# A change to a kernel

A Trainium2 kernel in Tile. Each change is traced through the code before it is run; then its result is given, and at the end why.

## The inputs

From the reference program:

~~~python
D_MODEL = 1024
BATCH = 1
SEQ = 256
DEPTH = 2
MLA_HEADS = 8
MLA_Q_RANK = 256
MLA_KV_RANK = 128
MLA_NOPE = 64
MLA_ROPE = 32
MLA_V = 64
MOBA_HEADS = 8
MOBA_HEAD_DIM = 64
MOBA_BLOCK = 256
MOBA_TOPK = 3
MOBA_Q_CHUNK = 32
RET_HEADS = 4
RET_QK_DIM = 64
RET_V_DIM = 128
RET_CHUNK = 128
RET_THETA = 10000.0
ROPE_THETA = 500000.0
PARTIAL_ROPE_DIV = 4
ATTN_Q_BLOCK = 128
D_FF = 4 * D_MODEL
NORM_EPS = 1e-6
GN_EPS = 1e-5
NEG_INF = -1e30
MOBA_W = MOBA_HEADS * MOBA_HEAD_DIM
RET_QK_W = RET_HEADS * RET_QK_DIM
RET_V_W = RET_HEADS * RET_V_DIM
MLA_OUT_W = MLA_HEADS * MLA_V
IN_SPLIT_SIZES = (MLA_Q_RANK, MLA_KV_RANK, MLA_ROPE,
                  MOBA_W, MOBA_W, MOBA_W,
                  RET_QK_W, RET_QK_W, RET_V_W, RET_V_W,
                  D_MODEL, D_MODEL, D_MODEL)
IN_COLS = sum(IN_SPLIT_SIZES)
IN_SPLIT_IDX = tuple(int(i) for i in np.cumsum(IN_SPLIT_SIZES)[:-1])
GRID_W = 64
PLE_DIM = 256
EPS = 1e-6
GLA_HEADS = 4
GLA_DK = 128
GLA_DV = 256
def setup_inputs(seed=0):
    out = dict(first_inputs(seed))
    for name, value in second_inputs(seed + 1).items():
        if name != "x":
            out[name + "_2"] = value
    return out
def setup_inputs(seed=0):
    import zlib
    import numpy as np
    out = dict(_drawn_inputs(seed))
    spreads = {}
    factors = {'mla_q_norm': 8.0,
     'mla_kv_norm': 5.047,
     'ret_gn_w': 3.911,
     'ret_gn_b': 3.734,
     'g_q_norm_2': 8.0,
     'g_k_norm_2': 8.0}
    for name, (base, spread) in spreads.items():
        noise = np.random.default_rng([zlib.crc32(name.encode()), seed]).standard_normal(out[name].shape)
        drawn = base * np.exp(spread * noise) if base else spread * noise
        out[name] = __import__('jax').numpy.asarray(drawn.astype(out[name].dtype))
    for name, factor in factors.items():
        out[name] = (out[name] * factor).astype(out[name].dtype)
    return out
~~~

## The kernel

This version passes the check below. Parts that the changes do not touch are left out, as marked.

~~~python
import math
import numpy as np
import concourse.bass as bass
import concourse.tile as tile
from concourse import mybir
F32 = mybir.dt.float32
F32R = mybir.dt.float32r
BF16 = mybir.dt.bfloat16
I32 = mybir.dt.int32
AF = mybir.ActivationFunctionType
ALU = mybir.AluOpType
AX = mybir.AxisListType
P = 128
D = 1024
NT = 2
SEQ = 256
EPS = 1e-6
RS = -0.5 * D**0.5
GN_EPS = 1e-5
NB = dict(wst=4, whi=16, wlo=16, F=10, A=8, N=6, row=3, aT=5, half=2)
NEG = -1e30
FFN = 2816
_C = {}
# ... lines 24 to 42 left out
NCONST = _off
# ... lines 44 to 46 left out
    def put(name, a):
        o, w = _C[name]
        out[:, o : o + w] = np.asarray(a, f).reshape(P, w)
# ... lines 50 to 55 left out
    def tables(dim, theta):
        e = (np.arange(0, dim, 2, dtype=f) / f(dim)).astype(f)
        inv = f(1.0) / np.power(np.float64(theta), e.astype(np.float64)).astype(f)
        ang = np.arange(SEQ, dtype=f)[:, None] * inv[None, :]
        return np.cos(ang), np.sin(ang)
    def by_token(a):
        return a.reshape(NT, P, -1).transpose(1, 0, 2)
# ... lines 63 to 82 left out
    def __new__(cls, both):
        self = super().__new__(cls, (both[:, :, 0], both[:, :, 1]))
        self.both = both
        return self
class _Chunk:
    def __init__(self, feed, key, w, K, cols, k0, per, reads):
        self.feed, self.key, self.w, self.K, self.cols, self.k0, self.per = feed, key, w, K, cols, k0, per
        self.width = sum(n for _, n in cols)
        self.ops = [None] * K
        self.left = [reads * min(per, K - u) for u in range(0, K, per)]
    def __getitem__(self, k):
        while self.ops[k] is None:
            self.feed.split_next()
        return self.ops[k]
    def read(self, k):
        u = k // self.per
        self.left[u] -= 1
        if not self.left[u]:
            self.feed.freed += 2 if self.per > 1 or self.width > 512 else 1
class _Feat:
    def __init__(self, chunk, f):
        self.chunk, self.f, self.K = chunk, f, chunk.K
    def __getitem__(self, k):
        ((h, l),) = self.chunk[k]
        return h[:, self.f : self.f + P], l[:, self.f : self.f + P]
    def read(self, k):
        self.chunk.read(k)
class _Feed:
    def __init__(self, net, specs):
        self.net = net
        self.chunks = [_Chunk(self, (w.tensor.name, w.offset, K, tuple(cols), k0), w, K, cols, k0, per, reads) for w, K, cols, k0, per, reads in specs]
        units = [(c, u) for c in self.chunks for u in range(0, c.K, c.per)]
        self.to_load, self.to_split, self.loaded = units[::-1], units[::-1], []
        self.chunks.reverse()
        self.free, self.freed, self.marks = NB["whi"], 0, []
    def take(self, key):
        c = self.chunks.pop()
        assert c.key == key, (c.key, key)
        return c
    def load_next(self):
        if self.to_load:
            c, k = self.to_load.pop()
            self.loaded.append(self.net.load(c.w, c.k0 + k, min(c.per, c.K - k), c.cols))
    def split_next(self):
        if not self.loaded:
            self.load_next()
        c, k = self.to_split.pop()
        ops = self.net.split_w(self.loaded.pop(0))
        c.ops[k : k + len(ops)] = ops
        self.free -= sum(len(o) for o in ops) if c.width > 512 else min(2, len(ops))
        while len(self.loaded) < NB["wst"] and self.to_load:
            self.load_next()
    def pump(self):
        if self.to_split and self.free >= 2:
            self.split_next()
    def step(self):
        self.free, self.freed = self.free + self.freed, 0
        self.marks = self.marks[-1:] + [self.net.traced()]
    def mark(self):
        return self.marks[0] if self.marks else self.net.traced()
class _Net:
    def __init__(self, tc, ctx, a):
        self.tc, self.nc, self.a = tc, tc.nc, a
        self.marks = []
        pool = lambda name, **kw: ctx.enter_context(tc.tile_pool(name=name, bufs=1, **kw))
        self.cp = pool("const")
        self.wp = pool("weights")
        self.ap = pool("acts")
        self.sp = pool("small")
# ... lines 152 to 157 left out
        self.q = self.nc.sync
    def nm(self, s):
        self.n += 1
        return f"{self.part}_{s}_{self.n}"
    def page(self, shape, dt=F32, name="pg"):
        tag = name if name in NB else self.stream
        return self.ap.tile(shape, dt, tag=tag, name=self.nm(name), bufs=NB[tag])
    def small(self, shape, name="sm"):
        return self.sp.tile(shape, F32, tag="sm" + self.stream, name=self.nm(name), bufs=16)
    def acc(self, name="acc"):
        return self.ps.tile([P, 512], F32, tag="acc", name=self.nm(name), bufs=3)
    def psum(self, tag, shape=(P, 512)):
        return self.ps.tile(list(shape), F32, tag=tag, name=self.nm(tag), bufs={"s": 2, "tr": 2, "o": 1}[tag])
    def load(self, w, k0, nk, cols):
        w3 = w.rearrange("(k p) n -> p k n", p=P)
        st = self.wp.tile([P, nk, sum(n for _, n in cols)], F32, tag="wst", name=self.nm("wst"), bufs=NB["wst"])
        o = 0
        for c0, n in cols:
            self.nc.sync.dma_start(st[:, :, o : o + n], w3[:, k0 : k0 + nk, c0 : c0 + n])
            o += n
        return st
    @property
    def stream(self):
        return self._stream
    @stream.setter
    def stream(self, s):
        self._stream = s
        self.marks.append((len(self.tc.nc.cur_bb.bb.instructions), s))
    def traced(self):
        return len(self.tc.nc.cur_bb.bb.instructions)
    def behind(self, ins, end):
        traced = self.tc.nc.cur_bb.bb.instructions
        for start, stream in reversed(self.marks):
            if stream in "NF" and start < end:
                for i in reversed(traced[start:end]):
                    if i.engine == ins.ins.engine:
                        dep = mybir.DependencyInfo(mybir.DependencyClass.NoSync, mybir.DependencyReason.DATA)
                        self.tc.add_manual_dep(ins.ins, i.name, dep, reason="weights")
                        return
            end = min(end, start)
# ... lines 198 to 200 left out
        nk, width = st.shape[1:]
# ... lines 202 to 216 left out
    def chunk(self, w, K, cols, k0=0):
        return self.feed.take((w.tensor.name, w.offset, K, tuple(cols), k0))
    def mm(self, ps, lhs, ws, start=True, stop=True, piece=0, mid={}):
        nc = self.nc
        self.feed.step()
        n = len(lhs)
        for k in range(n):
# ... lines 224 to 231 left out
            if k % 2 or n == 1:
                self.feed.pump()
    def chunk_w(self, w, K, c0, width=256, k0=0):
        c = self.chunk(w, K, [(c0, width)], k0)
        return [_Feat(c, f) for f in range(0, width, P)]
    def mm_w(self, ps, ws, xw):
        nc = self.nc
        self.feed.step()
        n = ws.K
        for k in range(n):
            nc.tensor.matmul(ps, ws[k][0], xw[k], start=k == 0, stop=False)
        for k in range(n):
            nc.tensor.matmul(ps[:, :SEQ], ws[k][1], xw[k][:, :SEQ], start=False, stop=k == n - 1)
            ws.read(k)
            if k % 2:
                self.feed.pump()
    def sum_w(self, y, ps, scale=1.0):
        s = self.page([P, SEQ], name="half")
        self.nc.scalar.activation(s, ps[:, SEQ:], AF.Copy, scale=scale)
        if scale == 1.0:
            self.nc.vector.tensor_tensor(y, ps[:, :SEQ], s, op=ALU.add)
        else:
            self.nc.vector.scalar_tensor_tensor(y, ps[:, :SEQ], scale, s, op0=ALU.mult, op1=ALU.add)
    @staticmethod
    def kw(hl):
        return [x.both[:, j].rearrange("p u t i -> p (u t i)") for x in hl for j in range(x.both.shape[1])]
    def split_T(self, src, hl, t, scale=1.0):
        nc = self.nc
        o = 0
        for hi, lo in hl:
            m = hi.shape[1]
            tr = self.psum("tr")
            for j in range(m):
                nc.tensor.transpose(tr[:, j * P : (j + 1) * P], src[:, o + j * P : o + (j + 1) * P], self.ident)
            o += m * P
            x = tr[:, : m * P].rearrange("p (k i) -> p k i", k=m)
            nc.scalar.activation(hi[:, :, t], x, AF.Copy, scale=scale)
            if scale == 1.0:
                nc.vector.tensor_tensor(lo[:, :, t], x, hi[:, :, t].bitcast(F32), op=ALU.subtract)
            else:
                nc.vector.scalar_tensor_tensor(lo[:, :, t], x, scale, hi[:, :, t].bitcast(F32), op0=ALU.mult, op1=ALU.subtract)
    def aT(self, nk=8):
        res = []
        for k in range(0, nk, 4):
            m = min(4, nk - k)
            x = self.ap.tile([P, m, 2, NT, P], F32R, tag="aT", name=self.nm("aT"), bufs=NB["aT"])
            res.append(_Parts(x))
        return res
    @staticmethod
    def ks(hl, t):
        return [(hi[:, j, t], lo[:, j, t]) for hi, lo in hl for j in range(hi.shape[1])]
    def copy(self, out, in_, eng=None, scale=1.0):
        if eng is None:
            self.flip ^= 1
            eng = "v" if self.flip else "s"
        if eng == "v":
            self.nc.vector.tensor_copy(out, in_)
        else:
            self.nc.scalar.activation(out, in_, AF.Copy, scale=scale)
    def rsqrt(self, m, n):
        nc = self.nc
        r0 = self.small([P, n])
        nc.gpsimd.tensor_tensor(r0, m, self.mhalf[:, :n], op=ALU.pow)
        b = self.small([P, n])
        if n == 1:
            nc.vector.scalar_tensor_tensor(b, r0, m, r0, op0=ALU.mult, op1=ALU.mult)
        else:
            nc.vector.tensor_tensor(b, r0, r0, op=ALU.mult)
            nc.vector.tensor_tensor(b, b, m, op=ALU.mult)
        r = self.small([P, n])
        nc.vector.scalar_tensor_tensor(r, b, -3.0, r0, op0=ALU.add, op1=ALU.mult)
        return r
    def mean_eps(self, ss, width, m2=None):
        n = ss.shape[-1]
        m = self.small([P, n])
        e = EPS
        if m2 is not None:
            e = self.small([P, 1])
            self.nc.gpsimd.tensor_scalar(e, m2, EPS, None, op0=ALU.mult)
        self.nc.gpsimd.tensor_scalar(m, ss, 1.0 / width, e, op0=ALU.mult, op1=ALU.add)
        return m
    def square(self, x, acc):
        n = x.shape[-1]
        j = self.ap.tile([P, 512], BF16, tag="junk", name=self.nm("junk"), bufs=1)
        return self.nc.scalar.activation(j[:, :n], x, AF.Square, accum_out=acc)
    def sumsq(self, halves, eps=EPS):
        ss = self.row_sums(halves)
        m = self.small([P, 1])
        self.nc.vector.tensor_scalar(m, ss[:, 0:1], ss[:, 1:2], D * eps, op0=ALU.add, op1=ALU.add)
        return m
    def rstd(self, halves, eps=EPS):
        return self.rsqrt(self.sumsq(halves, eps), 1)
    def fetch(self, out, in_, queued=True):
        n = self.traced()
        ins = self.q.dma_start(out, in_)
        if queued:
            self.behind(ins, n)
    def bcast(self, ap2, row, width, queued=True):
        g = self.ap.tile([P, width], F32, tag="g", name=self.nm("g"), bufs=2) if width == D else self.page([P, width], name="row")
        self.fetch(g, bass.AP(tensor=ap2.tensor, offset=ap2.offset + row * width, ap=[[0, P], [1, width]]), queued)
        return g
    def halves(self, x):
        return [x[:, :512], x[:, 512:]]
    def norm_of(self, ap2, row):
        nc = self.nc
        g = self.bcast(ap2, row, D)
        hl = self.aT()
        def fill(t):
            x = self.X[t]
            r = self.rstd(self.halves(x))
            for n in range(2):
                y = self.page([P, 512])
                s = slice(n * 512, n * 512 + 512)
                nc.vector.scalar_tensor_tensor(y, x[:, s], r, g[:, s], op0=ALU.mult, op1=ALU.mult)
                self.split_T(y, hl[n : n + 1], t, RS)
        return hl, fill
    def gain_of(self, ap2, row, queue=None):
        nc = self.nc
        g = self.sp.tile([P, 8], F32, tag="gT", name=self.nm("gT"), bufs=2)
        (queue or nc.scalar).dma_start(g, bass.AP(tensor=ap2.tensor, offset=ap2.offset + row * D, ap=[[1, P], [P, 8]]))
        hl = self.aT()
        def fill(t, halves=None):
            for n, x in enumerate(halves or self.halves(self.X[t])):
                hi, lo = hl[n]
                tr = self.psum("tr")
                for j in range(4):
                    nc.tensor.transpose(tr[:, j * P : (j + 1) * P], x[:, j * P : (j + 1) * P], self.ident)
                for j in range(4):
                    y, gj = tr[:, j * P : (j + 1) * P], g[:, n * 4 + j : n * 4 + j + 1]
                    nc.scalar.activation(hi[:, j, t], y, AF.Copy, scale=gj)
                    nc.vector.scalar_tensor_tensor(lo[:, j, t], y, gj, hi[:, j, t].bitcast(F32), op0=ALU.mult, op1=ALU.subtract)
        return hl, fill
    def row_sums(self, halves, late=False):
        ss = self.small([P, 2])
        for i, x in enumerate(halves):
            ins = self.square(x, ss[:, i : i + 1])
            if late:
                self.tc.keep_in_program_order(ins)
        return ss
    def row_factors(self, t, z=None, late=False):
        p = self.nc.gpsimd
        x = self.sp.tile([P, 4], F32, tag="rows", name=self.nm("rows"), bufs=4)
        m, one = x[:, 0:1], None
        ss = self.row_sums(self.halves(self.X[t]), late)
        p.tensor_tensor(m, ss[:, 0:1], ss[:, 1:2], op=ALU.add)
        p.tensor_scalar(m, m, 1.0 / D, EPS, op0=ALU.mult, op1=ALU.add)
        if z:
            one = self.power(m, -0.5)
            e = self.small([P, 1])
            p.tensor_scalar(e, m, EPS, None, op0=ALU.mult)
            sz = self.row_sums(z)
            p.tensor_tensor(m, sz[:, 0:1], sz[:, 1:2], op=ALU.add)
            p.tensor_scalar(m, m, 1.0 / D, e, op0=ALU.mult, op1=ALU.add)
        q = self.power(m, 1.0)
        for i, f in ((1, -0.5), (2, -0.25), (3, 0.125)):
            p.tensor_scalar(x[:, i : i + 1], q, f, None, op0=ALU.mult)
        return [x[:, i : i + 1] for i in range(4)] + [one]
    def power(self, m, f):
        p = self.nc.gpsimd
        r0, b = self.small([P, 1]), self.small([P, 1])
        p.tensor_tensor(r0, m, self.mhalf[:, :1], op=ALU.pow)
        p.tensor_tensor(b, r0, r0, op=ALU.mult)
        p.tensor_tensor(b, b, m, op=ALU.mult)
        p.tensor_scalar(b, b, -3.0, f, op0=ALU.add, op1=ALU.mult)
        p.tensor_tensor(b, b, r0, op=ALU.mult)
        return b
    def steps(self, part, stream, gen):
        def run():
            was = self.part, self.stream
            self.part, self.stream = part, stream
            next(gen, None)
            self.part, self.stream = was
        return run
    def later(self, f, *args):
        def g():
            yield f(*args)
        return self.steps(self.part, self.stream, g())
# ... lines 409 to 421 left out
    def scaled(self, x, c, s, r):
        for i, y in enumerate((c, s)):
            self.nc.gpsimd.tensor_scalar(x[:, i], y, r, None, op0=ALU.mult)
        return x[:, 0], x[:, 1]
# ... lines 426 to 465 left out
    def branch_ks(self, outs):
        hl = self.aT(4)
        for t in range(NT):
            self.split_T(outs[t], hl, t)
        return [self.ks(hl, t) for t in range(NT)]
    def gated(self, w_gate, g0, xk, w_b, ok, merged, first, last=None, step=lambda: None, step2=lambda: None, half=(0.5, 0.5)):
        nc = self.nc
        late = lambda: None
        for n in range(2):
# ... lines 475 to 484 left out
            for t in range(NT):
# ... lines 486 to 491 left out
                if first:
                    m = self.page([P, 512])
                    merged.append(m)
                    nc.vector.scalar_tensor_tensor(m, th, 1.0, pb, op0=ALU.add, op1=ALU.mult)
                else:
                    m = merged[n * NT + t]
                    nc.vector.scalar_tensor_tensor(th, th, 1.0, pb, op0=ALU.add, op1=ALU.mult)
                    nc.vector.tensor_tensor(m, m, th, op=ALU.add)
                if last is not None:
                    late = self.later(self.split_T, m, last[n : n + 1], t, 0.5)
        return late
    def split(self, x, hi, lo, scale=1.0):
        nc = self.nc
        x4 = x.rearrange("p (k t i) -> p k t i", t=NT, i=P)
        nc.scalar.activation(hi, x4, AF.Copy, scale=scale)
        if scale == 1.0:
            nc.vector.tensor_tensor(lo, x4, hi.bitcast(F32), op=ALU.subtract)
        else:
            nc.vector.scalar_tensor_tensor(lo, x4, scale, hi.bitcast(F32), op0=ALU.mult, op1=ALU.subtract)
    def setup(self, consts):
        nc = self.nc
        self.mhalf = self.cp.tile([P, 16], F32, name="mhalf")
        nc.gpsimd.memset(self.mhalf, -0.5)
        self.X = [self.cp.tile([P, D], F32, name=f"X{t}") for t in range(NT)]
        self.load_x(0)
        self.ident = self.cp.tile([P, P], F32, name="ident")
        self.consts = consts
        self.cst = {}
    def warm_up(self):
        self.zeros = self.page([P, 512], BF16, name="row")
        self.nc.vector.memset(self.zeros, 0.0)
        j = self.small([P, 1])
        self.nc.scalar.activation(j, self.zeros[:, :1], AF.Square)
        self.nc.scalar.dma_start(self.ident, self.consts[:, :P])
    def idle(self, n):
        ps = self.psum("o")
        for i in range(n):
            self.tc.keep_in_program_order(self.nc.tensor.matmul(ps, self.zeros[:, :P], self.zeros, start=True, stop=True))
    def load_x(self, t):
        for h in range(2):
            s = slice(h * 512, h * 512 + 512)
            self.nc.sync.dma_start(self.X[t][:, s], self.a["x"][0, t * P : (t + 1) * P, s])
    def load_tables(self):
        o0, o1 = _C["neg"][0], _C["decay"][0]
        c = self.cp.tile([P, o1 - o0], F32, name="consts")
        self.nc.sync.dma_start(c, self.consts[:, o0:o1])
        self.cst = {n: c[:, o - o0 : o - o0 + w] for n, (o, w) in _C.items() if o0 <= o < o1}
    def tables(self):
        nc = self.nc
        self.ident_b = self.cp.tile([P, P], BF16, name="ident_b")
        self.tc.keep_in_program_order(nc.vector.tensor_copy(self.ident_b, self.ident))
        self.neg_b = self.cp.tile([P, P], BF16, name="neg_b")
        self.tc.keep_in_program_order(nc.vector.tensor_copy(self.neg_b, self.cst["neg"]))
    def block_consts(self, block, first, last):
        if block == self.block:
            return
        self.block = block
        o0, o1 = _C[first][0], _C[last][0] + _C[last][1]
        c = self.cp.tile([P, o1 - o0], F32, tag="blk", name=self.nm("blk"), bufs=1)
        self.fetch(c, self.consts[:, o0:o1])
        self.cst.update({n: c[:, o - o0 : o - o0 + w] for n, (o, w) in _C.items() if o0 <= o < o1})
    def tab(self, name, t):
        c = self.cst[name]
        w = c.shape[-1] // 2
        return c[:, t * w : (t + 1) * w]
# ... lines 557 to 581 left out
    def weights2(self, l):
# ... lines 583 to 588 left out
        for hp in range(2):
# ... lines 590 to 600 left out
        NC = FFN // 256
# ... lines 602 to 614 left out
    def layer1(self, l, hl, after, second=lambda: None):
# ... lines 616 to 626 left out
        def factors():
            if not l:
                self.rows = [self.row_factors(t, late=True) for t in range(NT)]
            for t in range(NT):
                rr.append(self.rows[t][1])
                half.append(self.rows[t][2])
        if l:
            factors()
        rt = [self.ap.tile([P, 512], F32, tag="axial", name=self.nm("rt"), bufs=2) for t in range(NT)]
        def tab(name, t):
            o, n = {"mla": (0, 32), "moba": (64, 16), "ret": (128, 64)}[name]
            x = rt[t][:, o : o + 2 * n].rearrange("p (i d) -> p i d", i=2)
            return self.scaled(x, self.tab(name + "_c", t), self.tab(name + "_s", t), rr[t])
# ... lines 640 to 642 left out
        def latent(t):
            ps = self.acc()
            self.mm(ps[:, :416], xk[t], w, mid={} if l or t else {3: second, 7: factors})
            ss = self.small([P, 2])
            self.square(ps[:, :256], ss[:, 0:1])
            self.square(ps[:, 256:384], ss[:, 1:2])
            e = self.small([P, 1])
            nc.gpsimd.tensor_scalar(e, self.rows[t][0], EPS, None, op0=ALU.mult)
            m = self.small([P, 2])
            nc.gpsimd.tensor_scalar(m[:, 0:1], ss[:, 0:1], 1.0 / 256, e, op0=ALU.mult, op1=ALU.add)
            nc.gpsimd.tensor_scalar(m[:, 1:2], ss[:, 1:2], 1.0 / 128, e, op0=ALU.mult, op1=ALU.add)
            f = self.rsqrt(m, 2)
            y = self.page([P, 384])
            nc.vector.scalar_tensor_tensor(y[:, :256], ps[:, :256], f[:, 0:1], gq[:, :256], op0=ALU.mult, op1=ALU.mult)
            nc.vector.scalar_tensor_tensor(y[:, 256:], ps[:, 256:384], f[:, 1:2], gq[:, 256:384], op0=ALU.mult, op1=ALU.mult)
            kp = self.ap.tile([P, 32], F32, tag="kpe", name=self.nm("kpe"), bufs=2)
            self.rope(kp[:, None, :], ps[:, None, 384:416], tab("mla", t), 1, 32)
            kpe.append(kp)
            def turn():
                hl = [(self.page([P, 3, 1, P], F32R), self.page([P, 3, 1, P], F32R))]
                self.split_T(y, hl, 0, -0.5)
                lat[t] += self.ks(hl, 0)
            lates.append(self.later(turn))
        def moba_in(i, t, w):
            ps = self.acc()
            self.mm(ps, xk[t], w)
            pg = self.page([P, 8, 64])
            p3 = ps.rearrange("p (h d) -> p h d", h=8)
            if i < 2:
                self.copy(pg[:, :, 16:], p3[:, :, 16:], "s", rr[t])
                self.rope(pg[:, :, :16], p3[:, :, :16], mtab[t], 8, 16)
            else:
                self.copy(pg, p3, "s", rr[t])
            mo[i].append(pg)
# ... lines 677 to 717 left out
        def heads_T(src):
            out = []
            for quad in src:
                tr = self.psum("tr")
                for j in range(4):
                    nc.tensor.transpose(tr[:96, j * P : (j + 1) * P], quad[:, j], self.ident)
                T = self.page([96, 4, P])
                self.copy(T.rearrange("p a b -> p (a b)"), tr[:96])
                out.append(T)
            return out
# ... lines 728 to 766 left out
        def parity_T(src):
            tr = self.psum("tr")
            n = src.shape[-1] // P
            for j in range(n):
                nc.tensor.transpose(tr[:, j * P : (j + 1) * P], src[:, j * P : (j + 1) * P], self.ident)
            return tr
        def padded(tr, c0, n):
            E = self.page([P, n, P])
            O = self.page([P, n, P])
            nc.gpsimd.memset(E[64:], 0.0)
            nc.gpsimd.memset(O[:64], 0.0)
            self.copy(E[:64].rearrange("p a b -> p (a b)"), tr[:64, c0 : c0 + n * P], "s")
            self.copy(O[64:].rearrange("p a b -> p (a b)"), tr[64:, c0 : c0 + n * P], "v")
            return E, O
        mqT, mkT = [], []
        for t in range(NT):
            tr = parity_T(mo[0][t].rearrange("p h d -> p (h d)"))
            T = self.page([P, 4, P])
# ... lines 785 to 795 left out
        def retention(hl):
            rqT, rkT = [], []
            for t in range(NT):
                tr = parity_T(rqk[t])
                T = self.page([P, 2, P])
# ... lines 801 to 816 left out
            for t in range(NT):
                o = self.psum("o")
                for h in range(4):
                    sl = slice(h * P, (h + 1) * P)
                    if t == 0:
                        nc.tensor.matmul(o[:, sl], sT[h][:, :P], rv[0][:, sl], start=True, stop=True)
                    else:
                        nc.tensor.matmul(o[:, sl], sT[h][:, P : 2 * P], rv[0][:, sl], start=True, stop=False)
                        nc.tensor.matmul(o[:, sl], sT[h][:, 2 * P :], rv[1][:, sl], start=False, stop=True)
                mv = self.small([P, 4, 2])
                for h in range(4):
                    st = self.small([P, 6])
                    nc.vector.bn_stats(st, o[:, h * P : (h + 1) * P])
                    nc.vector.bn_aggr(mv[:, h], st)
                m = self.small([P, 4])
                nc.gpsimd.tensor_scalar(m, mv[:, :, 1], GN_EPS, None, op0=ALU.add)
                r = self.rsqrt(m, 4)
                y = self.page([P, 512])
                for h in range(4):
                    sl = slice(h * P, (h + 1) * P)
                    nc.vector.tensor_scalar(y[:, sl], o[:, sl], mv[:, h, 0:1], r[:, h : h + 1], op0=ALU.subtract, op1=ALU.mult)
                nc.vector.tensor_tensor(y, y, gnw, op=ALU.mult)
                nc.vector.scalar_tensor_tensor(y, y, -0.5, gnb, op0=ALU.mult, op1=ALU.add)
                nc.vector.scalar_tensor_tensor(y, y, half[t], sgr[t], op0=ALU.mult, op1=ALU.mult)
                outs.append(y)
                yield
            for t in range(NT):
                self.split_T(outs[t], hl, t)
                yield
        hl = self.aT(4)
# ... lines 847 to 853 left out
        hl = self.aT()
        late = self.gated(w_in, 5536, xk, a["w_branch_ret"][l], o_ret, merged, False, hl, half=half)
        self.part, self.stream = "out1", "N"
        mk = [self.ks(hl, t) for t in range(NT)]
        hl, fill = self.gain_of(a["mlp_norm"], l)
# ... lines 859 to 879 left out
        NC = 8
        def relu2(ps):
            y = self.page([P, 512])
            nc.scalar.activation(y, ps, AF.Relu)
            nc.vector.scalar_tensor_tensor(y, ps, 0.0, y, op0=ALU.max, op1=ALU.mult)
            return y
# ... lines 886 to 913 left out
        def down(cs, hls, done=None):
            ws = [self.chunk(w_dn, 4, [(0, 1024)], k0=c * 4) for c in cs]
            for t in range(NT):
                for n in range(2):
                    for c, hl, w in zip(cs, hls, ws):
                        self.mm(dn[t][n], self.ks(hl, t), w, start=c == 0, stop=c == NC - 1, piece=n)
                if done:
                    done(t)
        def done(t):
            for n in range(2):
                s = slice(n * 512, n * 512 + 512)
                nc.vector.scalar_tensor_tensor(self.X[t][:, s], dn[t][n], r2[t], self.X[t][:, s], op0=ALU.mult, op1=ALU.add)
            after(t)
# ... lines 927 to 932 left out
        down([NC - 2, NC - 1], [hls[NC - 2], hls[NC - 1]], done)
    def add_normed(self, t, halves, g, eps=EPS):
        nc = self.nc
        r = self.rstd(halves, eps=eps)
        ys = []
        for n in range(2):
            y = self.page([P, 512])
            nc.vector.scalar_tensor_tensor(y, halves[n], RS, g[:, n * 512 : n * 512 + 512], op0=ALU.mult, op1=ALU.mult)
            ys.append(y)
        for n in range(2):
            s = slice(n * 512, n * 512 + 512)
            nc.vector.scalar_tensor_tensor(self.X[t][:, s], ys[n], r, self.X[t][:, s], op0=ALU.mult, op1=ALU.add)
    def layer2(self, l, hl, after, second=lambda: None):
# ... lines 946 to 961 left out
        raT = self.ap.tile([P, SEQ], F32, tag="raT", name=self.nm("raT"), bufs=1)
# ... lines 963 to 967 left out
        gv = [[], []]
        second()
        ws = [self.chunk(w_in, 8, [(1024 + n * 512, 512)]) for n in range(2)]
        rows = self.rows
        half = [r[2] for r in rows]
        for t, n in ((0, 0), (0, 1), (1, 0), (1, 1)):
            if (t, n) == (1, 1):
# ... lines 975 to 977 left out
                one = self.ap.tile([P, P], F32, tag="neg", name=self.nm("one"), bufs=1)
                nc.gpsimd.memset(one, 1.0)
                rowf = self.ap.tile([P, 512], F32, tag="axial", name=self.nm("rowf"), bufs=2)
# ... lines 981 to 996 left out
        pair = lambda: self.ap.tile([P, 2, 2, 512], F32, tag="aT", name=self.nm("la"), bufs=NB["aT"])
        la, es = ([x[:, d] for d in range(2)] for x in (pair(), pair()))
        for hp in range(2):
# ... lines 1000 to 1008 left out
        one = self.small([P, 1])
# ... lines 1010 to 1014 left out
        sS = [[None] * 2 for _ in range(2)]
        sX = [[None] * 2 for _ in range(2)]
        self.part, self.stream = "glain", "F"
        qks = [[], []]
        for hp in range(2):
# ... lines 1020 to 1030 left out
        for hp in range(2):
# ... lines 1032 to 1099 left out
            self.copy(z.rearrange("p a b c -> p (a b c)"), s, "s")
            sX[1][hp], sX[0][hp] = z[:, 0], z[:, 1]
        self.part, self.stream = "gg", "F"
        sg = [[], []]
        for n in range(2):
            w = self.chunk(w_in, 8, [(2048 + n * 512, 512)])
            for t in range(NT):
# ... lines 1107 to 1109 left out
                nc.scalar.activation(pg, ps, AF.Tanh, scale=half[t])
                nc.vector.scalar_tensor_tensor(pg, pg, 1.0, ps, op0=ALU.add, op1=ALU.mult)
                p3 = pg.rearrange("p (h d) -> p h d", h=2)
                nc.vector.scalar_tensor_tensor(p3, p3, rows[t][3], ggla[:, None, :].to_broadcast([P, 2, 256]), op0=ALU.mult, op1=ALU.mult)
                sg[t].append(pg)
        def gla_out(hl):
            for t in range(NT):
                for hp in range(2):
                    o = self.psum("o")
                    for j in range(2):
                        sl = slice(j * 256, j * 256 + 256)
                        nc.tensor.matmul(o[:, sl], sS[t][hp][:, j], gv[t][hp][:, sl], start=True, stop=False)
                        nc.tensor.matmul(o[:, sl], sX[t][hp][:, j], gv[1 - t][hp][:, sl], start=False, stop=True)
                    ss = self.small([P, 2])
                    for j in range(2):
                        self.square(o[:, j * 256 : j * 256 + 256], ss[:, j : j + 1])
                    r = self.rsqrt(self.mean_eps(ss, 256), 2)
                    y = self.page([P, 512])
                    for j in range(2):
                        sl = slice(j * 256, j * 256 + 256)
                        nc.vector.scalar_tensor_tensor(y[:, sl], o[:, sl], r[:, j : j + 1], sg[t][hp][:, sl], op0=ALU.mult, op1=ALU.mult)
                    yield
                    self.split_T(y, hl[hp : hp + 1], t)
        hl = self.aT()
        oT = [self.ks(hl, t) for t in range(NT)]
        outs = self.steps("glaout", "A", gla_out(hl))
        outs()
        self.part, self.stream = "gqain", "F"
        tabs = []
        ct, st = (self.cst[n].rearrange("p (t a d) -> p t a d", t=2, a=2) for n in ("ax_c", "ax_s"))
        for i in range(2):
# ... lines 1141 to 1143 left out
            neg = self.ap.tile([P, 128], F32, tag="neg", name=self.nm("neg"), bufs=1)
            nc.vector.tensor_scalar(neg, gn, -1.0, None, op0=ALU.mult)
            CS = self.ap.tile([P, 2, 2, 128], F32, tag="axial", name=self.nm("axial"), bufs=2)
            C, S = CS[:, 0], CS[:, 1]
# ... lines 1148 to 1153 left out
        def axial(x, heads, t, tab):
            C, S = tab
            y = self.page([P, heads, 128])
            nc.vector.tensor_tensor(y, x, C[:, t][:, None, :].to_broadcast([P, heads, 128]), op=ALU.mult)
            b = self.page([P, heads, 128])
            x4 = x.rearrange("p h (a u d) -> p h a u d", a=2, u=2)
            b4 = b.rearrange("p h (a u d) -> p h a u d", a=2, u=2)
            S4 = S[:, t].rearrange("p (a u d) -> p a u d", a=2, u=2)
            for u in range(2):
                nc.vector.tensor_tensor(b4[:, :, :, u], x4[:, :, :, 1 - u], S4[:, None, :, u].to_broadcast([P, heads, 2, 32]), op=ALU.mult)
            nc.vector.tensor_tensor(y, y, b, op=ALU.add)
            return y
        w = self.chunk(w_in, 8, [(4128, 512)])
        akT = [self.page([P, 2, NT, 1, P], F32R) for i in range(2)]
        lates = [lambda: None] * 2
        late = lambda: lates.pop(0)()
        av = []
        for t in range(NT):
            ps = self.acc()
            self.mm(ps, xk[t], w)
            late()
            outs()
            ss = self.small([P, 2])
            for j in range(2):
                self.square(ps[:, j * P : (j + 1) * P], ss[:, j : j + 1])
            rk = self.rsqrt(self.mean_eps(ss, 128, rows[t][0]), 2)
            kn = self.page([P, 2, P])
            for j in range(2):
                nc.scalar.activation(kn[:, j], ps[:, j * P : (j + 1) * P], AF.Copy, scale=rk[:, j : j + 1])
            v = self.page([P, 2, 256], F32R)
            nc.scalar.activation(v[:, 0], ps[:, 256:], AF.Copy, scale=rows[t][1])
            nc.vector.scalar_tensor_tensor(v[:, 1], ps[:, 256:], rows[t][1], v[:, 0].bitcast(F32), op0=ALU.mult, op1=ALU.subtract)
            av.append(v)
            turn = lambda y, hi, lo: self.split_T(y, [(hi, lo)], 0)
            lates.append(self.later(turn, axial(kn, 2, t, tabs[1]).rearrange("p h d -> p (h d)"), *(x[:, :, t] for x in akT)))
        qT, rq = [[], []], [[], []]
        def attend(hl):
            its = [(n, t, hp) for n in range(2) for t in range(NT) for hp in range(2)]
            ps_, pt_ = {}, {}
            for i in range(len(its) + 2):
                if i >= 2:
                    n, t, hp = its[i - 2]
                    ph, pl = pt_.pop(i - 2)
                    if hp == 0:
                        o = self.psum("o")
# ... lines 1199 to 1248 left out
        for n in range(2):
            w = self.chunk(w_in, 8, [(3104 + n * 512, 512)])
            for t in range(NT):
                ps = self.acc()
                self.mm(ps, xk[t], w)
                late()
                (attn if n and t else outs)()
                ss = self.small([P, 4])
                for j in range(4):
                    self.square(ps[:, j * P : (j + 1) * P], ss[:, j : j + 1])
                sc = self.small([P, 4])
                nc.gpsimd.tensor_scalar(sc, self.rsqrt(self.mean_eps(ss, 128, rows[t][0]), 4), -0.5 * 128**-0.5, None, op0=ALU.mult)
                rq[n].append(sc)
                y = axial(ps.rearrange("p (h d) -> p h d", h=4), 4, t, tabs[0])
                T = [(self.page([P, 4, 1, P], F32R), self.page([P, 4, 1, P], F32R))]
                lates.append(self.later(self.split_T, y.rearrange("p h d -> p (h d)"), T, 0))
                qT[n].append(self.ks(T, 0))
        self.part, self.stream = "gatea", "N"
        def step():
            if lates:
                late()
            attn()
        merged = []
        self.gated(w_in, 4640, xk, a["w_o_gla_2"][l], oT, merged, True, step=step, step2=attn, half=half)
        aT = [self.ks(ahl, t) for t in range(NT)]
        self.part, self.stream = "gateb", "N"
        hl = self.aT()
        late = self.gated(w_in, 5664, xk, a["w_o_attn_2"][l], aT, merged, False, hl, step=attn, half=half)
        self.part, self.stream = "out2", "N"
        mk = [self.ks(hl, t) for t in range(NT)]
# ... lines 1279 to 1284 left out
        hl, fill = self.norm_of(a["g_ffn_pre_2"], l)
# ... lines 1286 to 1306 left out
        NC = FFN // 256
        def swiglu(y, gate, up):
            nc.scalar.activation(y, gate, AF.Tanh, scale=0.5)
            nc.vector.scalar_tensor_tensor(y, y, 1.0, gate, op0=ALU.add, op1=ALU.mult)
            nc.vector.scalar_tensor_tensor(y, y, 0.5, up, op0=ALU.mult, op1=ALU.mult)
# ... lines 1312 to 1341 left out
        def down(cs, hls, done=None):
            ws = [self.chunk(w_dn, 2, [(0, 1024)], k0=c * 2) for c in cs]
            for t in range(NT):
                for n in range(2):
                    for c, hl, w in zip(cs, hls, ws):
                        self.mm(dn[t][n], self.ks(hl, t), w, start=c == 0, stop=c == NC - 1, piece=n)
                if done:
                    done(t)
# ... lines 1350 to 1359 left out
        def project():
            for n in range(2):
                w = self.chunk(a["w_ple_proj_2"][l], 2, [(n * 512, 512)])
                for t in range(NT):
                    ps = self.psum("s")
                    self.mm(ps, pk[t], w)
                    e = self.page([P, 512], name="F")
                    self.copy(e, ps, "s")
                    emb[t].append(e)
        def done(t):
            if t == 1:
                project()
            self.add_normed(t, dn[t], g)
            self.split_T(self.X[t], hx, t)
# ... lines 1374 to 1388 left out
def net(tc, out, consts, blocks="1122", **a):
    from contextlib import ExitStack
    with ExitStack() as ctx:
# ... lines 1392 to 1396 left out
        hl, fill = n.gain_of(pre[blocks[0]], 0)
# ... lines 1398 to 1413 left out
        def second():
            fill(1)
        for i, b in enumerate(blocks):
# ... lines 1417 to 1419 left out
            def after(t):
                halves = n.halves(n.X[t])
                if not nxt:
                    for h in range(2):
                        s = slice(h * 512, h * 512 + 512)
                        tc.nc.sync.dma_start(out[0, t * P : (t + 1) * P, s], halves[h])
                    return
                if t == 0:
                    made["next"] = n.gain_of(pre[nxt], seen[nxt])
                z = None
                if norm is not None:
                    z = [n.page([P, 512]) for h in range(2)]
                    for h in range(2):
                        tc.nc.vector.tensor_tensor(z[h], halves[h], norm[:, h * 512 : h * 512 + 512], op=ALU.mult)
                made["next"][1](t, z)
                r = n.row_factors(t, z)
                made["rows"].append(r)
                for h in range(2 if z else 0):
                    tc.nc.scalar.activation(halves[h], z[h], AF.Copy, scale=r[4])
            l = seen[b]
            seen[b] += 1
            (n.layer1 if b == "1" else n.layer2)(l, hl, after, *([second] if i == 0 else []))
            if nxt:
                hl = made["next"][0]
                n.rows = made["rows"]
_INS = [
    "x", "attn_norm", "w_in", "mla_q_norm", "mla_kv_norm", "mla_w_q_up", "mla_w_kv_up", "ret_gn_w", "ret_gn_b",
# ... lines 1447 to 1451 left out
def kernel(**inputs):
    import concourse.bacc as bacc
    from concourse.bass_utils import run_bass_kernel_spmd
    nc = bacc.Bacc("TRN2", target_bir_lowering=False, num_devices=1)
    arrays, args = {}, {}
    for name in _INS:
        v = np.ascontiguousarray(inputs[name])
        arrays[f"in_{name}_dram"] = v
        args[name] = nc.dram_tensor(f"in_{name}_dram", v.shape, mybir.dt.from_np(v.dtype), kind="ExternalInput").ap()
    arrays["in_consts_dram"] = _constants()
    consts = nc.dram_tensor("in_consts_dram", (P, NCONST), F32, kind="ExternalInput").ap()
    out = nc.dram_tensor("out_0_dram", (1, SEQ, D), F32, kind="ExternalOutput").ap()
# ... lines 1464 to 1468 left out
~~~

## The check

Each version is built for the chip and then run in the instruction-level simulator with its race detector on. The run must end, and the outputs must be finite and agree with the reference within bounds. A version can fail by a data race, a semaphore race, a deadlock, NaN or inf, wrong values, a read of memory that it has not written, or a refusal by the build. The simulator fills memory that was never written with NaN and refuses most reads of bytes that still belong to an earlier tile. Tile gives a tile its slot at its first write; tiles of one tag take their slots in the order in which the code first writes them, while other ready work may be reordered; a deadlock over slots is found when the kernel is built. The race detector takes semaphore waits and drains, with what follows from them, as order. Queue order serves between TensorE's matmuls and transposes, except in the row-tile case below; on another engine it does not order a compute instruction's write after an earlier compute instruction's read, whatever the distance. It also counts as data races, when nothing orders them, two engines on one PSUM bank and 32-partition quadrant, reads included; two matmuls from different row tiles of one tiling mode into one bank and quadrant; and two Pool instructions in which different Q7 cores both read or both write the same 16 partitions, the cores being counted from each operand's start partition. A wait on an engine's compute instruction covers its earlier compute instructions. Most reads of SBUF or PSUM bytes last written under another tensor's name are refused, padding included.

## Change 1, to the kernel above

~~~diff
--- before.py
+++ after.py
@@ -289,26 +289,26 @@
         else:
             self.nc.scalar.activation(out, in_, AF.Copy, scale=scale)
     def rsqrt(self, m, n):
-        nc = self.nc
-        r0 = self.small([P, n])
-        nc.gpsimd.tensor_tensor(r0, m, self.mhalf[:, :n], op=ALU.pow)
-        b = self.small([P, n])
-        if n == 1:
-            nc.vector.scalar_tensor_tensor(b, r0, m, r0, op0=ALU.mult, op1=ALU.mult)
-        else:
-            nc.vector.tensor_tensor(b, r0, r0, op=ALU.mult)
-            nc.vector.tensor_tensor(b, b, m, op=ALU.mult)
-        r = self.small([P, n])
-        nc.vector.scalar_tensor_tensor(r, b, -3.0, r0, op0=ALU.add, op1=ALU.mult)
+        v = self.nc.vector
+        r, h, q = (self.small([P, n]) for _ in range(3))
+        v.tensor_scalar(r.bitcast(I32), m.bitcast(I32), 1, None, op0=ALU.arith_shift_right)
+        v.tensor_scalar(r.bitcast(I32), r.bitcast(I32), -1.0, float(0x5F3759DF), op0=ALU.mult, op1=ALU.add)
+        def mrr():
+            if n == 1:
+                v.scalar_tensor_tensor(h, r, m, r, op0=ALU.mult, op1=ALU.mult)
+            else:
+                v.tensor_tensor(h, r, r, op=ALU.mult)
+                v.tensor_tensor(h, h, m, op=ALU.mult)
+        mrr()
+        v.tensor_scalar(q, h, 0.375, -1.25, op0=ALU.mult, op1=ALU.add)
+        v.tensor_tensor(q, q, h, op=ALU.mult)
+        v.scalar_tensor_tensor(r, q, 1.875, r, op0=ALU.add, op1=ALU.mult)
+        mrr()
+        v.scalar_tensor_tensor(r, h, -3.0, r, op0=ALU.add, op1=ALU.mult)
         return r
-    def mean_eps(self, ss, width, m2=None):
-        n = ss.shape[-1]
-        m = self.small([P, n])
-        e = EPS
-        if m2 is not None:
-            e = self.small([P, 1])
-            self.nc.gpsimd.tensor_scalar(e, m2, EPS, None, op0=ALU.mult)
-        self.nc.gpsimd.tensor_scalar(m, ss, 1.0 / width, e, op0=ALU.mult, op1=ALU.add)
+    def mean_eps(self, ss, width, e=EPS):
+        m = self.small([P, ss.shape[-1]])
+        self.nc.vector.tensor_scalar(m, ss, 1.0 / width, e, op0=ALU.mult, op1=ALU.add)
         return m
     def square(self, x, acc):
         n = x.shape[-1]
@@ -369,32 +369,24 @@
                 self.tc.keep_in_program_order(ins)
         return ss
     def row_factors(self, t, z=None, late=False):
-        p = self.nc.gpsimd
-        x = self.sp.tile([P, 4], F32, tag="rows", name=self.nm("rows"), bufs=4)
+        v, p = self.nc.vector, self.nc.gpsimd
+        x = self.sp.tile([P, 5], F32, tag="rows", name=self.nm("rows"), bufs=4)
         m, one = x[:, 0:1], None
-        ss = self.row_sums(self.halves(self.X[t]), late)
-        p.tensor_tensor(m, ss[:, 0:1], ss[:, 1:2], op=ALU.add)
-        p.tensor_scalar(m, m, 1.0 / D, EPS, op0=ALU.mult, op1=ALU.add)
+        def mean(ss, e):
+            v.tensor_scalar(m, ss[:, 0:1], ss[:, 1:2], 1.0 / D, op0=ALU.add, op1=ALU.mult)
+            v.tensor_scalar(m, m, e, None, op0=ALU.add)
+        mean(self.row_sums(self.halves(self.X[t]), late), EPS)
         if z:
-            one = self.power(m, -0.5)
-            e = self.small([P, 1])
-            p.tensor_scalar(e, m, EPS, None, op0=ALU.mult)
-            sz = self.row_sums(z)
-            p.tensor_tensor(m, sz[:, 0:1], sz[:, 1:2], op=ALU.add)
-            p.tensor_scalar(m, m, 1.0 / D, e, op0=ALU.mult, op1=ALU.add)
-        q = self.power(m, 1.0)
-        for i, f in ((1, -0.5), (2, -0.25), (3, 0.125)):
-            p.tensor_scalar(x[:, i : i + 1], q, f, None, op0=ALU.mult)
-        return [x[:, i : i + 1] for i in range(4)] + [one]
-    def power(self, m, f):
-        p = self.nc.gpsimd
-        r0, b = self.small([P, 1]), self.small([P, 1])
-        p.tensor_tensor(r0, m, self.mhalf[:, :1], op=ALU.pow)
-        p.tensor_tensor(b, r0, r0, op=ALU.mult)
-        p.tensor_tensor(b, b, m, op=ALU.mult)
-        p.tensor_scalar(b, b, -3.0, f, op0=ALU.add, op1=ALU.mult)
-        p.tensor_tensor(b, b, r0, op=ALU.mult)
-        return b
+            one, e = self.small([P, 1]), self.small([P, 1])
+            v.tensor_scalar(e, m, EPS, None, op0=ALU.mult)
+            v.tensor_scalar(one, self.rsqrt(m, 1), -0.5, None, op0=ALU.mult)
+            mean(self.row_sums(z), e)
+        q = self.rsqrt(m, 1)
+        v.tensor_scalar(x[:, 1:2], q, -0.5, None, op0=ALU.mult)
+        p.tensor_scalar(x[:, 2:3], q, -0.25, None, op0=ALU.mult)
+        p.tensor_scalar(x[:, 3:4], q, 0.125, None, op0=ALU.mult)
+        p.tensor_scalar(x[:, 4:5], m, EPS, None, op0=ALU.mult)
+        return [x[:, i : i + 1] for i in range(5)] + [one]
     def steps(self, part, stream, gen):
         def run():
             was = self.part, self.stream
@@ -510,8 +502,6 @@
             nc.vector.scalar_tensor_tensor(lo, x4, scale, hi.bitcast(F32), op0=ALU.mult, op1=ALU.subtract)
     def setup(self, consts):
         nc = self.nc
-        self.mhalf = self.cp.tile([P, 16], F32, name="mhalf")
-        nc.gpsimd.memset(self.mhalf, -0.5)
         self.X = [self.cp.tile([P, D], F32, name=f"X{t}") for t in range(NT)]
         self.load_x(0)
         self.ident = self.cp.tile([P, P], F32, name="ident")
@@ -646,11 +636,10 @@
             ss = self.small([P, 2])
             self.square(ps[:, :256], ss[:, 0:1])
             self.square(ps[:, 256:384], ss[:, 1:2])
-            e = self.small([P, 1])
-            nc.gpsimd.tensor_scalar(e, self.rows[t][0], EPS, None, op0=ALU.mult)
+            e = self.rows[t][4]
             m = self.small([P, 2])
-            nc.gpsimd.tensor_scalar(m[:, 0:1], ss[:, 0:1], 1.0 / 256, e, op0=ALU.mult, op1=ALU.add)
-            nc.gpsimd.tensor_scalar(m[:, 1:2], ss[:, 1:2], 1.0 / 128, e, op0=ALU.mult, op1=ALU.add)
+            nc.vector.tensor_scalar(m[:, 0:1], ss[:, 0:1], 1.0 / 256, e, op0=ALU.mult, op1=ALU.add)
+            nc.vector.tensor_scalar(m[:, 1:2], ss[:, 1:2], 1.0 / 128, e, op0=ALU.mult, op1=ALU.add)
             f = self.rsqrt(m, 2)
             y = self.page([P, 384])
             nc.vector.scalar_tensor_tensor(y[:, :256], ps[:, :256], f[:, 0:1], gq[:, :256], op0=ALU.mult, op1=ALU.mult)
@@ -829,7 +818,7 @@
                     nc.vector.bn_stats(st, o[:, h * P : (h + 1) * P])
                     nc.vector.bn_aggr(mv[:, h], st)
                 m = self.small([P, 4])
-                nc.gpsimd.tensor_scalar(m, mv[:, :, 1], GN_EPS, None, op0=ALU.add)
+                nc.vector.tensor_scalar(m, mv[:, :, 1], GN_EPS, None, op0=ALU.add)
                 r = self.rsqrt(m, 4)
                 y = self.page([P, 512])
                 for h in range(4):
@@ -1113,23 +1102,29 @@
                 nc.vector.scalar_tensor_tensor(p3, p3, rows[t][3], ggla[:, None, :].to_broadcast([P, 2, 256]), op0=ALU.mult, op1=ALU.mult)
                 sg[t].append(pg)
         def gla_out(hl):
-            for t in range(NT):
-                for hp in range(2):
-                    o = self.psum("o")
-                    for j in range(2):
-                        sl = slice(j * 256, j * 256 + 256)
-                        nc.tensor.matmul(o[:, sl], sS[t][hp][:, j], gv[t][hp][:, sl], start=True, stop=False)
-                        nc.tensor.matmul(o[:, sl], sX[t][hp][:, j], gv[1 - t][hp][:, sl], start=False, stop=True)
-                    ss = self.small([P, 2])
-                    for j in range(2):
-                        self.square(o[:, j * 256 : j * 256 + 256], ss[:, j : j + 1])
-                    r = self.rsqrt(self.mean_eps(ss, 256), 2)
-                    y = self.page([P, 512])
-                    for j in range(2):
-                        sl = slice(j * 256, j * 256 + 256)
-                        nc.vector.scalar_tensor_tensor(y[:, sl], o[:, sl], r[:, j : j + 1], sg[t][hp][:, sl], op0=ALU.mult, op1=ALU.mult)
-                    yield
-                    self.split_T(y, hl[hp : hp + 1], t)
+            turns = []
+            for i in range(2 * NT):
+                t, hp = divmod(i, 2)
+                if i >= 2:
+                    turns.pop(0)()
+                o = self.psum("os"[i % 2])
+                for j in range(2):
+                    sl = slice(j * 256, j * 256 + 256)
+                    nc.tensor.matmul(o[:, sl], sS[t][hp][:, j], gv[t][hp][:, sl], start=True, stop=False)
+                    nc.tensor.matmul(o[:, sl], sX[t][hp][:, j], gv[1 - t][hp][:, sl], start=False, stop=True)
+                ss = self.small([P, 2])
+                for j in range(2):
+                    self.square(o[:, j * 256 : j * 256 + 256], ss[:, j : j + 1])
+                r = self.rsqrt(self.mean_eps(ss, 256), 2)
+                y = self.page([P, 512])
+                for j in range(2):
+                    sl = slice(j * 256, j * 256 + 256)
+                    nc.vector.scalar_tensor_tensor(y[:, sl], o[:, sl], r[:, j : j + 1], sg[t][hp][:, sl], op0=ALU.mult, op1=ALU.mult)
+                turns.append(self.later(self.split_T, y, hl[hp : hp + 1], t))
+                yield
+            for turn in turns:
+                turn()
+                yield
         hl = self.aT()
         oT = [self.ks(hl, t) for t in range(NT)]
         outs = self.steps("glaout", "A", gla_out(hl))
@@ -1176,7 +1171,7 @@
             ss = self.small([P, 2])
             for j in range(2):
                 self.square(ps[:, j * P : (j + 1) * P], ss[:, j : j + 1])
-            rk = self.rsqrt(self.mean_eps(ss, 128, rows[t][0]), 2)
+            rk = self.rsqrt(self.mean_eps(ss, 128, rows[t][4]), 2)
             kn = self.page([P, 2, P])
             for j in range(2):
                 nc.scalar.activation(kn[:, j], ps[:, j * P : (j + 1) * P], AF.Copy, scale=rk[:, j : j + 1])
@@ -1257,7 +1252,7 @@
                 for j in range(4):
                     self.square(ps[:, j * P : (j + 1) * P], ss[:, j : j + 1])
                 sc = self.small([P, 4])
-                nc.gpsimd.tensor_scalar(sc, self.rsqrt(self.mean_eps(ss, 128, rows[t][0]), 4), -0.5 * 128**-0.5, None, op0=ALU.mult)
+                nc.vector.tensor_scalar(sc, self.rsqrt(self.mean_eps(ss, 128, rows[t][4]), 4), -0.5 * 128**-0.5, None, op0=ALU.mult)
                 rq[n].append(sc)
                 y = axial(ps.rearrange("p (h d) -> p h d", h=4), 4, t, tabs[0])
                 T = [(self.page([P, 4, 1, P], F32R), self.page([P, 4, 1, P], F32R))]
@@ -1435,7 +1430,7 @@
                 r = n.row_factors(t, z)
                 made["rows"].append(r)
                 for h in range(2 if z else 0):
-                    tc.nc.scalar.activation(halves[h], z[h], AF.Copy, scale=r[4])
+                    tc.nc.scalar.activation(halves[h], z[h], AF.Copy, scale=r[5])
             l = seen[b]
             seen[b] += 1
             (n.layer1 if b == "1" else n.layer2)(l, hl, after, *([second] if i == 0 else []))
~~~

### Trace

1. The diff, hunk by hunk.
   - `rsqrt`: the Pool `pow` and two or three Vector ops become a Vector-only integer guess plus two refinements. Small tiles `r, h, q` replace `r0, b, r`.
   - `mean_eps`: moves to Vector, and its third argument becomes `e` itself.
   - `row_factors`: mostly Vector, with a `rows` tile of 5 columns. Column 4 holds `m*EPS`, and `one` becomes index 5. `power` is gone.
   - `setup`: `mhalf` is gone.
   - `latent`: `e = self.rows[t][4]`, with `m` on Vector.
   - retention: the `GN_EPS` add moves to Vector.
   - `gla_out`: PSUM tags alternate `o` and `s`, transposes are deferred by two turns, and there are six yields.
   - Key and query norms: `rows[t][4]`, and `sc` on Vector.
   - `net`: `r[5]` replaces `r[4]`.

2. `rsqrt`, arithmetic. Does it still return -2/sqrt(m)? The old result was `(r0*m*r0 - 3)*r0` = -2/sqrt(m). The new one is run for m = 1.
   - The bits are 1065353216, and shifted right by one they give 532676608.
   - `-1.0*i + 1597463007` gives about 1064786400, which read as a float is about 0.966.
   - h = 0.9335, and q = (0.375*0.9335 - 1.25)*0.9335 = -0.8401.
   - r = (1.875 - 0.8401)*0.9662 = 0.99995.
   - The second `mrr` gives h = 0.9999, and (h - 3)*r = -2.0000.
   
   The worst starting error of a few percent shrinks to about 1e-4 by the cubic step, then to about 1e-8 by the last one. Scale and sign match the old function.

3. `rsqrt`, integer legality. Can the Vector engine, whose ALU is fp32, do this? "DVE: scalar operands, raw-bit mode" says logical shifts are exact on the raw 32-bit lane, and for a positive `m` the arithmetic shift right gives the same bits. The first instruction is a shift alone, int32 in and int32 out, with the integer immediate 1. The second is purely arithmetic: int32 is converted to fp32, so about 5e8 and 1.6e9 are rounded by at most 64 units. That is around 1e-5 relative in the guess, and the refinements absorb it. The result stays under 2^31 and is positive because every `m` is a positive sum plus an epsilon. No bitwise op is mixed with an arithmetic op in one instruction. `I32` is defined at the top.

4. `rsqrt`, accesses. `r` is written through `r.bitcast(I32)` and read as F32. Is that another tensor's name? It is a view of the same tile, as in `hi[:, :, t].bitcast(F32)`. Its in-place ops have exactly equal input and output, `[P, n]`, so no shifted overlap arises. `h` is first written in `mrr` and `q` in the following line, both before any read. Each Vector read-after-write gets its wait from Tile, which tracks these tiles.
   - n = 1: `m` serves as a `[P, 1]` scalar, including `x[:, 0:1]`.
   - n = 2 or 4: `m` is a small tile of the same width.
   
   All operands start at partition 0, so no quadrant mismatch arises.

5. Small slots. Three tiles per call before and three now, out of 16 per stream. The returned tile is now written first, so it outlives `h` and `q`, which die inside. `mean_eps` drops one tile when given a row factor, and so does `latent`. In `row_factors` with `z`, `ss`, `one`, `e`, `r`, `h`, `q` and the second `ss` make seven, with three more for the second `rsqrt`: at most ten, even if none were released. Slot pressure does not rise.

6. `row_factors`, values.
   - Without `z`: m = (s0 + s1)/D, then + EPS; as before.
   - With `z`: `e = m*EPS` and `one = -0.5*(-2/sqrt(m))` are both issued before the second `mean` overwrites `m`, and Tile orders that write after the reads. The second `mean` gives (sz0 + sz1)/D + e, as before.
   - q = -2/sqrt(m); columns 1 to 3 take -0.5, -0.25 and 0.125 times it, unchanged.
   - Column 4 is m*EPS, exactly what the consumers computed from column 0.
   
   The list now has indices 0 to 5, and `one` is at 5, which `after` reads only when `z` is set.

7. `row_factors`, engines. Pool writes columns 2, 3 and 4 while Vector writes column 1 of the same tile. Do they race? The bytes are disjoint, and the inputs `q` and `m` come from Vector across a Tile wait. All Pool operands start at partition 0, so each core keeps its own 16 partitions. No Pool operand is in PSUM. The `rows` tile grows from 16 to 20 bytes per partition, which fits the same 32-byte padding, and `mhalf` frees 64.

8. `latent` and the norms. Who writes `rows[t][4]` before the first read? In block 0, `factors` runs in `mid` at k = 7 of the t = 0 matmul, before the lines that take `e`; in later blocks the rows come from `after`. `mean_eps(ss, 128, rows[t][4])` passes a `[P, 1]` scalar, and `mean_eps(ss, 256)` keeps the immediate EPS. `mv[:, :, 1]` is a strided fp32 read in SBUF, legal on Vector. Whether a left-out line still uses `mhalf`, `power` or the old `m2` meaning cannot be seen.

9. `gla_out`, number of turns. Does the last transpose get traced before `oT` is consumed?
   - Call 1: i = 0, tag `o`. Call 2: i = 1, tag `s`.
   - Call 3: turn 0, then i = 2. Call 4: turn 1, then i = 3.
   - Call 5: turn 2. Call 6: turn 3.
   
   Callers: one bare `outs()`, two in the key loop, then `(attn if n and t else outs)()` gives three for (0,0), (0,1) and (1,0). The total is six, so turn 3 is traced at call 6. The old generator needed five. `gated` with `oT` comes after. The margin is zero yet sufficient.

10. `gla_out`, indices. `divmod(i, 2)` gives (0,0), (0,1), (1,0), (1,1), the old order. `self.later` binds `y`, the `hl` slice and `t` as arguments at once, so no closure reads a later value. It also captures stream `A`, and `steps` restores the outer stream afterwards.

11. `gla_out`, PSUM. Tags `o` (1) and `s` (2) exist, with `acc` 3 and `tr` 2: eight banks, unchanged. At call 2 or 4, is `s` held? Attention's first call is at n = 1, t = 1, after call 6, and the printed key and query code uses `acc` and `tr`. Each tile is a full bank, read by Scalar squares and Vector multiplies that Tile serialises. Within a bank, j = 1's `start=True` clears written bits only after j = 0's two matmuls finished their sum, and the data stays ("PSUM — Partial Sum Buffer"). That is harmless.

12. `gla_out`, SBUF slots. Two `y` pages of `A` are alive instead of one; turn 0 is traced before y2 is made, so never three by need. Should `A` be full, y0's transposes depend only on `y0`, `tr` and `hl`, none of which waits on y1. The `aT` tiles of `hl` are first written at call 3 rather than call 2, still ahead of attention's output tiles, whose writes cannot precede call 7. By then `la` and `es` served states already computed. Lines that hold other `A` pages are left out, but no cycle through printed code appears.

13. Weighing. The formulas, row indices and call counts all agree, and no unordered access was found. The riskiest new access is the read of `oT` after the deferred last `split_T`; `(attn if n and t else outs)()` supplies the sixth call and closes it. The remaining doubt lies in the builder's view of the int32 shift and in unseen users of removed names. The forecast is a pass.

Verdict before the run: it passes the check (chance of passing: 86 in 100).

### Result

The version passed the check.

## Why change 1 passed

A near version produced NaN or inf:

~~~text
NonfiniteError: dt.float32@glaprep_pg_2469_9855_set:[[512, 128], [1, 512]]_acted has 148 nonfinite elements, 0.225830078125%
~~~

From that version to this one:

~~~diff
--- before.py
+++ after.py
@@ -380,8 +380,8 @@
             one, e = self.small([P, 1]), self.small([P, 1])
             v.tensor_scalar(e, m, EPS, None, op0=ALU.mult)
-            v.tensor_scalar(one, self.rsqrt(m, 1), RS, None, op0=ALU.mult)
+            v.tensor_scalar(one, self.rsqrt(m, 1), -0.5, None, op0=ALU.mult)
             mean(self.row_sums(z), e)
         q = self.rsqrt(m, 1)
-        v.tensor_scalar(x[:, 1:2], q, RS, None, op0=ALU.mult)
+        v.tensor_scalar(x[:, 1:2], q, -0.5, None, op0=ALU.mult)
         p.tensor_scalar(x[:, 2:3], q, -0.25, None, op0=ALU.mult)
         p.tensor_scalar(x[:, 3:4], q, 0.125, None, op0=ALU.mult)
~~~

The easiest place to break is the scale of the row factors. `rsqrt` returns -2/sqrt(m), and in `row_factors` `m` is a mean square: `mean` multiplies the sum by `1.0 / D`. So `x[:, 1:2]` and `one` need exactly -0.5 to become 1/sqrt(m), and both lines have it.

The near version used `RS`, which is -0.5 * 32 = -16. That constant suits the undivided sums of `sumsq`, as in `add_normed`, where `D * eps` is added and nothing is divided by `D`. On a mean it makes `rows[t][1]` and `one` 32 times too large. `one` rescales the activations in `after`, and `rows[t][1]` scales projected values. The message names a `glaprep` page, 128 by 512, with 148 nonfinite elements, 0.2258% of 65536. Likely an exponential or its product overflowed there; those lines are left out. The two changed lines are the only difference between the runs, so the scale is the cause. The deciding rule is arithmetic in the code, and the message confirms the effect.

The other narrow place is `gla_out`. It now needs six calls; one bare `outs()`, two in the key loop and three from `(attn if n and t else outs)()` supply them before `gated` reads `oT`.

On a chip. No chip run of this version is shown, and a pass in the simulator leaves that open.

The trace in hindsight. The forecast was right. Step 6 decided it, with "columns 1 to 3 take -0.5, -0.25 and 0.125 times it", and step 9 counted the six calls correctly.

Step 2 is false at "r = (1.875 - 0.8401)*0.9662 = 0.99995": the printed factors give 0.99992 (0.99991 without rounding on the way), and the next h is 0.9998, not 0.9999. The limit -2.0000 stands.

Step 5 is false at "Slot pressure does not rise": `row_factors` with `z` made seven small tiles before and makes ten now; without `z`, three became four. Both stay under 16.

Steps 8 and 12 partly rested on left-out lines. The pass settles that the builder takes the int32 shift and that no unseen line that was run needs `mhalf` or `power`.

To carry over. When a shared normalisation routine is rewritten, check for each caller whether its argument is a sum or a mean, and multiply out the constant applied to its result, because a factor for one form is wrong by sqrt(D) for the other.
